# A change to a kernel

A Trainium2 kernel in Tile. Each change is traced through the code before it is run; then its result is given, and at the end why.

## The inputs

From the reference program:

~~~python
D_MODEL = 2048
BATCH = 1
SEQ = 512
DEPTH = 1
DEC_BATCH = 8
DEC_SEQ = 1
PAST_LEN = 4096
PAGE_SIZE = 128
MIX_WIDTH = D_MODEL
DN_WIDTH = MIX_WIDTH // 2
DN_HEADS = 8
DN_HEAD_DIM = DN_WIDTH // DN_HEADS
CONV_W = 4
CHUNK = 64
POOL_WIDTH = MIX_WIDTH - DN_WIDTH
POOL_WINDOWS = (2, 4, 8, 16)
N_POOL_GROUPS = len(POOL_WINDOWS)
POOL_GROUP = POOL_WIDTH // N_POOL_GROUPS
POOL_BUF = max(POOL_WINDOWS) - 1
D_FF = -(-8 * D_MODEL // (3 * 256)) * 256
IN_COLS = 4 * DN_WIDTH + 2 * DN_HEADS + POOL_WIDTH
EPS = 1e-6
kernel_name = "hymba_gdn_pool_decoder_step"
_drawn_inputs = setup_inputs
def setup_inputs(seed: int = 0) -> dict:
    key = jax.random.key(seed)
    ks = jax.random.split(key, 20)
    f32 = jnp.float32
    def nrm(k, shape, scale):
        return jax.random.normal(k, shape, f32) * scale
    x_prompt = nrm(ks[0], (BATCH, SEQ, D_MODEL), 1.0)
    x_sample = nrm(ks[1], (DEC_BATCH, DEC_SEQ, D_MODEL), 1.0)
    state_delta = nrm(ks[2], (DEPTH, DEC_BATCH, DN_HEADS, DN_HEAD_DIM, DN_HEAD_DIM), DN_HEAD_DIM ** -0.5)
    state_conv = nrm(ks[3], (DEPTH, DEC_BATCH, CONV_W - 1, 3 * DN_WIDTH), 1.0)
    state_pool = nrm(ks[4], (DEPTH, DEC_BATCH, POOL_BUF, POOL_WIDTH), 1.0)
    norm_mix = 1.0 + nrm(ks[5], (DEPTH, D_MODEL), 0.02)
    w_in = nrm(ks[6], (DEPTH, D_MODEL, IN_COLS), D_MODEL ** -0.5)
    conv_w = nrm(ks[7], (DEPTH, CONV_W, 3 * DN_WIDTH), CONV_W ** -0.5)
    a_log = jnp.log(jax.random.uniform(ks[8], (DEPTH, DN_HEADS), f32, 1.0, 16.0))
    dt = jnp.exp(jax.random.uniform(ks[9], (DEPTH, DN_HEADS), f32, math.log(1e-3), math.log(1e-1)))
    dt_bias = dt + jnp.log(-jnp.expm1(-dt))
    dn_norm = 1.0 + nrm(ks[10], (DEPTH, DN_HEAD_DIM), 0.02)
    w_pool = nrm(ks[11], (DEPTH, N_POOL_GROUPS, POOL_GROUP, POOL_GROUP), POOL_GROUP ** -0.5)
    pool_scale = 1.0 + nrm(ks[12], (DEPTH, POOL_WIDTH), 0.1)
    w_out = nrm(ks[13], (DEPTH, MIX_WIDTH, D_MODEL), (2 * DEPTH * MIX_WIDTH) ** -0.5)
    norm_ffn = 1.0 + nrm(ks[14], (DEPTH, D_MODEL), 0.02)
    w_gate_up = nrm(ks[15], (DEPTH, D_MODEL, 2 * D_FF), D_MODEL ** -0.5)
    w_down = nrm(ks[16], (DEPTH, D_FF, D_MODEL), (2 * DEPTH * D_FF) ** -0.5)
    norm_final = 1.0 + nrm(ks[17], (D_MODEL,), 0.02)
    return {"x_prompt": x_prompt, "x_sample": x_sample,
            "state_delta": state_delta, "state_conv": state_conv, "state_pool": state_pool,
            "norm_mix": norm_mix, "w_in": w_in, "conv_w": conv_w, "a_log": a_log,
            "dt_bias": dt_bias, "dn_norm": dn_norm, "w_pool": w_pool, "pool_scale": pool_scale,
            "w_out": w_out, "norm_ffn": norm_ffn, "w_gate_up": w_gate_up, "w_down": w_down,
            "norm_final": norm_final}
def setup_inputs(seed=0):
    import zlib
    import numpy as np
    out = dict(_drawn_inputs(seed))
    spreads = {}
    factors = {'dn_norm': 8.0, 'norm_ffn': 5.457, 'norm_final': 2.816}
    for name, (base, spread) in spreads.items():
        noise = np.random.default_rng([zlib.crc32(name.encode()), seed]).standard_normal(out[name].shape)
        drawn = base * np.exp(spread * noise) if base else spread * noise
        out[name] = __import__('jax').numpy.asarray(drawn.astype(out[name].dtype))
    for name, factor in factors.items():
        out[name] = (out[name] * factor).astype(out[name].dtype)
    return out
~~~

## The kernel

This version passes the check below. Parts that the changes do not touch are left out, as marked.

~~~python
from contextlib import ExitStack
import concourse.bass as bass
import concourse.tile as tile
from concourse import mybir
from concourse._compat import with_exitstack
from concourse.masks import make_identity
F32 = mybir.dt.float32
F32R = mybir.dt.float32r
I32 = mybir.dt.int32
AF = mybir.ActivationFunctionType
ALU = mybir.AluOpType
AX = mybir.AxisListType
PSUM = bass.MemoryType.PSUM
DRAM = bass.MemoryType.DRAM
P = 128
D = 2048
KT = D // P
NB = 8
SEQ = 512
NTOK = NB + SEQ
# ... lines 21 to 24 left out
EPS = 1e-6
POOLBUF = 15
CHUNKS = ((0, 264), (264, 520))
HALF = NTOK // 2
FP = FT // 2
SIZES = (7, 7, 8)
HG = 8
BUFS = {
    "ext": 2, "y": 1, "ys": 2, "g3": 3, "junk": 1, "ss": 2, "rr": 2, "nb": 1, "u": 1, "tm": 2, "xt_": 1, "uu": 2,
    "qts": 1, "fq": 2, "aq": 1, "vs": 1, "R": 2, "W": 2, "S": 2, "so": 2, "ro": 2, "s0": 2, "s2": 1, "kd": 4, "st": 2,
}
SKEW = 3
AHEAD = 2000
# ... lines 38 to 40 left out
    def add(self, task, track=0, delay=0):
# ... lines 42 to 56 left out
def decoder_kernel(ctx, tc, x_prompt, x_sample, state_delta, state_conv, state_pool, norm_mix, w_in,
# ... lines 58 to 61 left out
    te, act, dve, pool, sp = nc.tensor, nc.scalar, nc.vector, nc.gpsimd, nc.sync
    const = ctx.enter_context(tc.tile_pool(name="const", bufs=1))
    dram = ctx.enter_context(tc.tile_pool(name="dram", bufs=1, space=DRAM))
    ps_mm = ctx.enter_context(tc.tile_pool(name="ps_mm", bufs=3, space=PSUM))
    ps_dn = ctx.enter_context(tc.tile_pool(name="ps_dn", bufs=5, space=PSUM))
    wpl = ctx.enter_context(tc.tile_pool(name="wpl", bufs=3))
    xs_ = ExitStack()
    xpl = xs_.enter_context(tc.tile_pool(name="xpl", bufs=1))
    mpl = ctx.enter_context(tc.tile_pool(name="mpl", bufs=1, side="right"))
    c1s = ExitStack()
    c1 = c1s.enter_context(tc.tile_pool(name="c1", bufs=1, side="right"))
    def pst():
        return ps_dn.tile([P, 512], F32, tag="dn", name="dn")
    ident = const.tile([P, P], F32, name="ident")
    make_identity(nc, ident)
    ones = const.tile([P, P], F32, name="ones")
    pool.memset(ones, 1.0)
    triu = c1.tile([P, P], F32, name="triu")
    pool.affine_select(out=triu, in_=ones, compare_op=ALU.is_ge, fill=0.0, base=0,
                       pattern=[[1, P]], channel_multiplier=-1)
    stril = c1.tile([P, P], F32, name="stril")
    pool.affine_select(out=stril, in_=ones, compare_op=ALU.is_gt, fill=0.0, base=0,
                       pattern=[[-1, P]], channel_multiplier=1)
    mneg = c1.tile([P, P], F32, name="mneg")
# ... lines 86 to 88 left out
    striu = c1.tile([P, P], F32, name="striu")
    pool.affine_select(out=striu, in_=ones, compare_op=ALU.is_gt, fill=0.0, base=0,
                       pattern=[[1, P]], channel_multiplier=-1)
    i32 = c1.tile([P, 32], F32, name="i32")
    s32 = c1.tile([P, 32], F32, name="s32")
    for q in range(4):
        r = slice(32 * q, 32 * q + 32)
        pool.tensor_copy(i32[r, :], ident[r, r])
# ... lines 97 to 100 left out
    pool.memset(epst, EPS)
    xh = xpl.tile([P, KT, NTOK], F32R, name="xh")
    xl = xpl.tile([P, KT, NTOK], F32R, name="xl")
    mixa = mpl.tile([P, 8, NTOK], F32, name="mixa")
    mixb = mpl.tile([P, 8, NTOK], F32, name="mixb")
    mix = [mixa[:, k, :] for k in range(8)] + [mixb[:, k, :] for k in range(8)]
    xhk = [xh[:, k, :] for k in range(KT)]
    xlk = [xl[:, k, :] for k in range(KT)]
    xs_d = dram.tile([KT, P, NTOK], F32, name="xs_d")
    h_d = dram.tile([KT, P, NTOK], F32, name="h_d")
    a_d = dram.tile([FP, P, 8, HALF], F32, name="a_d")
    weave = Weave()
    def granule(view, k0, n, mcols, parts=None):
        raw = wpl.tile([P, HG * P], F32, tag="raw", name="raw")
        hi = wpl.tile([P, HG * P], F32R, tag="hi", name="hi")
        lo = wpl.tile([P, HG * P], F32R, tag="lo", name="lo")
        f = n * mcols
        def load():
            sp.dma_start(raw[:, :f].rearrange("p (k c) -> p k c", k=n), view[:, k0:k0 + n, :])
        def cut(eng):
            if eng is act:
                act.copy(hi[:, :f], raw[:, :f])
            else:
                dve.tensor_tensor(lo[:, :f], raw[:, :f], hi[:, :f].bitcast(F32), op=ALU.subtract)
        if parts is None:
            with tc.high_priority(offset=AHEAD):
# ... lines 127 to 129 left out
        else:
            parts.append((load, cut))
        return (hi[:, :f].rearrange("p (k c) -> p k c", k=n),
                lo[:, :f].rearrange("p (k c) -> p k c", k=n))
    def weights(view, K, parts=None):
# ... lines 135 to 138 left out
        for n in sizes:
            hi, lo = granule(view, k0, n, P, parts)
# ... lines 141 to 144 left out
    def accumulators():
        return [ps_mm.tile([P, c1 - c0], F32, tag="mm", name="mm") for c0, c1 in CHUNKS]
    def step(acc, w, hi, lo, ci, k):
        c0, c1 = CHUNKS[ci]
        wh, wl = w[k]
        te.matmul(acc[ci], wh, hi[k][:, c0:c1], start=(k == 0), stop=False)
        te.matmul(acc[ci], wh, lo[k][:, c0:c1], start=False, stop=False)
        te.matmul(acc[ci], wl, hi[k][:, c0:c1], start=False, stop=(k == len(w) - 1))
    def product(w, hi, lo, evict, acc=None, done=0, skew=SKEW):
        K = len(w)
        acc = acc or accumulators()
        def finish(ci):
            with tc.high_priority(offset=AHEAD):
                evict(ci, *CHUNKS[ci], acc[ci])
        for i in range(K + skew):
            if i < K:
                if i >= done:
                    step(acc, w, hi, lo, 0, i)
                if i == K - 1:
                    finish(0)
            if i >= skew:
                step(acc, w, hi, lo, 1, i - skew)
# ... lines 167 to 170 left out
    def split(hi, lo, src):
        act.copy(hi, src)
        dve.tensor_tensor(lo, src, hi.bitcast(F32), op=ALU.subtract)
    def part(hk, half, k0=0, k1=8):
        return (mixa, mixb)[hk][:, k0:k1, HALF * half:HALF * half + HALF]
    def subtract(dst, a, b, eng=dve):
        n = dst.shape[1]
        for r in (slice(0, n // 2), slice(n // 2, n)):
            eng.tensor_tensor(dst[:, r, :], a[:, r, :], b[:, r, :], op=ALU.subtract)
    def mixed(k0, k1):
        b11, t1, b21, b22 = (part(hk, half, k0, k1) for hk in range(2) for half in range(2))
        subtract(b22, b22, t1)
        subtract(b21, b21, b22)
        subtract(t1, b22, b11, pool)
    def pow_mhalf(out, src):
        n = src.shape[0]
        pool.tensor_tensor(out, src, mhalf[:n, :src.shape[1]], op=ALU.pow)
    def rsqrt_wide(r, v, t):
        act.activation(t, v, AF.Sqrt)
        dve.reciprocal(r, t)
        dve.tensor_tensor(t, v, r, op=ALU.mult)
        dve.tensor_tensor(t, t, r, op=ALU.mult)
        dve.tensor_scalar(t, t, -0.5, 1.5, op0=ALU.mult, op1=ALU.add)
        dve.tensor_tensor(r, r, t, op=ALU.mult)
    def win_view(c0):
# ... lines 196 to 202 stand in the diff
    def nmix(k):
        return prm[:, 96 + k:97 + k]
    def nffn(k):
        return prm[:, 112 + k:113 + k]
    def nfin(k):
        return prm[:, 128 + k:129 + k]
    def pscale(k):
        return prm[:, 144 + k:145 + k]
    dnw = prm[:, 152:153]
    with tc.tile_pool(name="ph0", bufs=2) as ph0, tc.high_priority(offset=10 * AHEAD), tc.manual_schedule():
        pr1 = ph0.tile([P, P], F32, name="pr1", bufs=1)
# ... lines 214 to 220 stand in the diff
            return slice(NB + P * (ti - 1), NB + P * ti) if ti else slice(0, NB)
        def square_sums(ti, eng, cols=slice(0, D), j=0):
            src, out = xts[ti][:, cols], ss0[:, 2 * ti + j:2 * ti + j + 1]
            sq = ph0.tile([P, D], mybir.dt.bfloat16, name=f"sq{j}", bufs=1)[:, :src.shape[1]]
            if eng is act:
                act.activation(sq, src, AF.Square, accum_out=out)
            else:
                dve.scalar_tensor_tensor(sq, src, 1.0, src, op0=ALU.mult, op1=ALU.mult, accum_out=out)
        def roots(ti, parts=1):
            s, r = ss0[:, 2 * ti:2 * ti + 1], rs0[:, ti:ti + 1]
            if parts == 2:
                dve.tensor_tensor(s, s, ss0[:, 2 * ti + 1:2 * ti + 2], op=ALU.add)
            dve.tensor_scalar(s, s, 1.0 / D, EPS, op0=ALU.mult, op1=ALU.add)
            pow_mhalf(r, s)
        def spread(ti):
            dg = ph0.tile([P, P], F32, name="dg")
            dve.tensor_scalar(dg, ident, rs0[:, ti:ti + 1], None, op0=ALU.mult)
            pb = pst()
            te.matmul(pb[:, :P], ones, dg, start=True, stop=True)
            return pb
        def rows(ti, pb):
            dve.tensor_copy(rb[:, span(ti)], pb[:, :P])
        class Block:
            def __init__(self, ti, kg):
                self.ti, self.kg = ti, kg
                self.half = (mixa, mixb)[kg // 2]
                self.raw = self.half[:, 4 * (kg % 2):4 * (kg % 2) + 4, span(ti)]
                self.hi = xh[:, 4 * kg:4 * kg + 4, span(ti)]
                self.lo = xl[:, 4 * kg:4 * kg + 4, span(ti)]
            def turn(self):
                self.pt = pt = pst()
                for kk in range(4):
                    k = 4 * self.kg + kk
                    te.transpose(pt[:, kk * P:(kk + 1) * P], xts[self.ti][:, k * P:(k + 1) * P], ident)
            def fetch(self):
# ... lines 256 to 264 stand in the diff
                eng.tensor_tensor(self.lo, self.xm, self.hi.bitcast(F32), op=ALU.subtract)
        def load_x(ti):
            sp.dma_start(xts[ti], x_prompt[0][P * (ti - 1):P * ti, :])
        load_x(1)
        sp.dma_start(pr1[96:112, :], norm_mix[0].rearrange("(t p) -> t p", p=P))
        sp.dma_start(pr1[112:128, :], norm_ffn[0].rearrange("(t p) -> t p", p=P))
        sp.dma_start(pr1[0:96, :], conv_w[0].rearrange("i (t p) -> (i t) p", p=P))
        load_x(2)
        sp.dma_start(xts[0], x_sample.rearrange("b s (k p) -> (b s k) p", p=P))
        parts = []
# ... lines 275 to 284 stand in the diff
        sp.dma_start(pr2[24:25, :], dn_norm[0:1, :])
        sp.dma_start(adt[:, 0:H], a_log[0:1, :].broadcast_to([P, H]))
        sp.dma_start(adt[:, H:2 * H], dt_bias[0:1, :].broadcast_to([P, H]))
        pool.affine_select(out=sel, in_=ones[:, 0:NB], compare_op=ALU.is_ge, fill=0.0, base=0,
                           pattern=[[-KT, NB]], channel_multiplier=1)
        pool.affine_select(out=sel, in_=sel, compare_op=ALU.is_ge, fill=0.0, base=KT - 1,
                           pattern=[[KT, NB]], channel_multiplier=-1)
        ptp = pst()
        te.transpose(ptp[:, 0:128], pr1, ident)
        dve.tensor_copy(prm[:, 0:128], ptp[:, 0:128])
        acc_first, acc_second = accumulators(), accumulators()
        B = [Block(ti, kg) for ti in (1, 2) for kg in range(4)]
        B += [Block(ti, kg) for ti, kg in ((3, 0), (3, 1), (4, 0), (4, 1), (3, 2), (4, 2), (3, 3), (4, 3))]
        def first(ci, k0, k1):
            for k in range(k0, k1):
                step(acc_first, w_first, xhk, xlk, ci, k)
        def second(ci, k0, k1):
            for k in range(k0, k1):
                step(acc_second, w_second, xhk, xlk, ci, k)
# ... lines 304 to 436 stand in the diff
    HB = H * NB
    u_d = dram.tile([HB, P], F32, name="u_d")
    kns = const.tile([P, H, NB], F32, name="kns")
    sgb = const.tile([P, 2, H, NB], F32, name="sgb")
    with ExitStack() as p1:
        p1.enter_context(tc.manual_schedule(engines={mybir.EngineType.PE}))
        gt = p1.enter_context(tc.tile_pool(name="gt", bufs=1))
        d1 = p1.enter_context(tc.tile_pool(name="d1", bufs=1))
        def d1tile(tag, shape, name, dtype=F32):
            return d1.tile(shape, dtype, tag=tag, name=name, bufs=BUFS[tag])
# ... lines 447 to 452 left out
                        x[1] += n
                        return x[0][:, x[1] - n:x[1]]
                raise ValueError(n)
            return take
        gcs = gt.tile([P, NCH, H], F32, name="gcs")
        negc = gt.tile([P, NCH, H], F32, name="negc")
        edec = gt.tile([P, NCH, H], F32, name="edec")
        egl = gt.tile([P, NCH, H], F32, name="egl")
# ... lines 461 to 466 stand in the diff
                pa = pst()[:32, :c1 - c0]
                for k in range(KT):
                    te.matmul(pa, wba[:, k, :], xh[:, k, c0:c1], start=(k == 0), stop=False)
# ... lines 470 to 476 stand in the diff
                te.transpose(pt[:, 32 * c:32 * c + 32], bas[:, NB + P * c:NB + P * (c + 1)], ident[:32, :32])
            pt2 = pst()
            te.transpose(pt2[:NB, 0:32], bas[:, 0:NB], ident[:32, :32])
            bt2 = take(160).rearrange("p (c j) -> p c j", c=5)
            dve.memset(bt2[:, 4, :], 0.0)
            dve.tensor_copy(bt2[:, 0:4, :], pt[:, 0:128].rearrange("p (c j) -> p c j", c=4))
            dve.tensor_copy(bt2[:NB, 4, :], pt2[:NB, 0:32])
            bt = take(80).rearrange("p (c j) -> p c j", c=5)
# ... lines 485 to 497 left out
            dve.tensor_tensor(ax, bt[:, :, 8:16], db.rearrange("p (o h) -> p o h", o=1).broadcast_to([P, 5, H]),
# ... lines 499 to 512 left out
            dve.scalar_tensor_tensor(gtok, ax, -1.0, al.rearrange("p (o h) -> p o h", o=1).broadcast_to([P, 5, H]),
# ... lines 514 to 519 left out
            te.matmul(pg[:, 64:96], ones, g4, start=True, stop=True)
# ... lines 521 to 536 left out
            dve.tensor_tensor(ds_, es.rearrange("p a (h o) -> p (a h) o", o=1).broadcast_to([NB, 2 * H, NB]),
                              ident[:NB, :NB].rearrange("p (o b) -> p o b", o=1).broadcast_to([NB, 2 * H, NB]),
# ... lines 539 to 541 left out
            te.matmul(pe_[:, 0:128], ones[:NB, :], ds_.rearrange("p a b -> p (a b)"), start=True, stop=True)
# ... lines 543 to 545 left out
        ccs = gt.tile([P, NB, 24], F32, name="ccs")
        ccp = gt.tile([P, 3, 24], F32, name="ccp")
        pcs = gt.tile([P, NB, 8], F32, name="pcs")
# ... lines 549 to 552 left out
        def load_rows(rows, tags):
            out = []
            r0 = 0
            for tag in tags:
                n = min(rows.shape[0] - r0, SEQ)
                if n < P:
                    nt = d1tile(tag, [P, P], "nt")
                    sp.dma_start(nt[:n, :], rows[r0:r0 + n, :])
                    out.append((r0, [nt[:n, :]]))
                else:
                    n = n // P * P
                    nt = d1tile(tag, [P, NCH, P], "nt")
                    sp.dma_start(nt[:, :n // P, :], rows[r0:r0 + n, :].rearrange("(j p) c -> p j c", p=P))
# ... lines 566 to 568 left out
        def turned(dst, pieces):
            for r0, tiles in pieces:
                pt = pst()
                n = 0
                for t in tiles:
                    m = t.shape[0]
                    te.transpose(pt[:, n:n + m], t, ident[:m, :m])
                    n += m
                dve.tensor_copy(dst[:, r0:r0 + n], pt[:, :n])
                yield 1
        def states():
            take = scratch("u", "nb")
            sct = take(576).rearrange("p (b i t) -> p b i t", b=NB, i=3)
            conv_rows = load_rows(state_conv[0].rearrange("b i (t p) -> (b i t) p", p=P), ("uu", "R"))
            pool_rows = load_rows(state_pool[0].rearrange("b j (t p) -> (b j t) p", p=P), ("uu", "xt_", "R"))
# ... lines 584 to 586 left out
            for i in range(3):
                wv = prm[:, i * 24:(i + 1) * 24].rearrange("p (t o) -> p t o", o=1).broadcast_to([P, 24, NB])
# ... lines 589 to 621 left out
            return a.rearrange("p (c j) -> p c j", c=NCH)
        def bc3(a):
            return a.rearrange("p (c o) -> p c o", o=1).broadcast_to([P, NCH, P])
        def ck(c):
            return slice(P * c, P * (c + 1))
        def qkv_tile(sec, h, out, w=None, acc=None, done=0):
            t = sec * 8 + h
            ext = d1tile("ext", [P, 3 + SEQ], "ext")
# ... lines 630 to 639 stand in the diff
                for ci, (c0, c1) in enumerate(CHUNKS):
                    evict(ci, c0, c1, acc[ci])
            y = d1tile("y", [P, SEQ], "y")
            dve.tensor_scalar(y, ext[:, 0:SEQ], cw(0, t), None, op0=ALU.mult)
            for i in range(1, 4):
                dve.scalar_tensor_tensor(y, ext[:, i:i + SEQ], cw(i, t), y, op0=ALU.mult, op1=ALU.add)
            act.activation(out, y, AF.Silu)
            pool.tensor_copy(ccp[:, :, t], ext[:, SEQ:SEQ + 3])
        def decay(h):
            gcb = d1tile("g3", [P, SEQ], "gcb")
            sp.dma_start(gcb, gcr_d[h:h + 1, :].broadcast_to([P, SEQ]))
            dm = d1tile("g3", [P, SEQ], "dm")
            for c in range(NCH):
                dve.scalar_tensor_tensor(dm[:, ck(c)], gcb[:, ck(c)], gcs[:, c, h:h + 1], mneg,
                                         op0=ALU.subtract, op1=ALU.min)
# ... lines 655 to 660 left out
        def keys(h):
            kT, nn = mixb[:, h % 4, 0:SEQ], mixb[:, 4 + h % 4, 0:SEQ]
# ... lines 663 to 668 left out
            for c in range(NCH):
                te.transpose(ktp[:, ck(c)], kT[:, ck(c)], ident)
            ss = d1tile("ss", [P, NCH], "ss")
            squares(ktp, ss)
            dve.tensor_scalar(ss, ss, EPS, None, op0=ALU.add)
            rr = d1tile("rr", [P, NCH], "rr")
            pow_mhalf(rr, ss)
# ... lines 676 to 686 left out
            for q in range(4):
                r = slice(32 * q, 32 * q + 32)
                sp.dma_start(nd_d[h, q].rearrange("c s j -> s c j"), nn3[r, :, r])
            for q in range(4):
                r = slice(32 * q, 32 * q + 32)
                pool.memset(nn3[r, :, r], 0.0)
        def eliminate(b):
            hs = slice(4 * b, 4 * b + 4)
# ... lines 695 to 700 left out
            for t in range(31, 0, -1):
# ... lines 702 to 704 left out
                dve.tensor_tensor(tv, nb[:, 0:t, t:t + 1].broadcast_to([64, t, w]),
                                  u[:, t:t + 1, t:32].broadcast_to([64, t, w]), op=ALU.mult)
                dve.tensor_tensor(u[:, 0:t, t:32], u[:, 0:t, t:32], tv, op=ALU.subtract)
# ... lines 708 to 712 left out
        def delta(h, qT, vT):
            kT, nn, kd = mixb[:, h % 4, 0:SEQ], mixb[:, 4 + h % 4, 0:SEQ], kds[h]
# ... lines 715 to 719 left out
            qts = d1tile("qts", [P, SEQ], "qts")
            dve.tensor_tensor(qts, qT, gcb, op=ALU.mult)
# ... lines 722 to 725 left out
            act.copy(xt_, xp)
            qtp = pst()
            for c in range(NCH):
                te.transpose(qtp[:, ck(c)], qT[:, ck(c)], ident)
            ss = d1tile("ss", [P, NCH], "ss")
            squares(qtp, ss)
            dve.tensor_scalar(ss, ss, EPS, None, op0=ALU.add)
            fq = d1tile("fq", [P, NCH], "fq")
            pow_mhalf(fq, ss)
# ... lines 735 to 738 left out
            for it in range(3):
# ... lines 740 to 742 left out
                nxt = d1tile("uu", [P, SEQ], "uu")
# ... lines 744 to 753 left out
                if it == 1:
                    vtp = pst()
                    for c in range(NCH):
                        te.transpose(vtp[:, ck(c)], vT[:, ck(c)], ident)
# ... lines 758 to 762 left out
            for c in range(NCH):
# ... lines 764 to 776 left out
                act.copy(W, wp[:, 0:P])
# ... lines 778 to 783 left out
                else:
                    dve.scalar_tensor_tensor(S2, S, egl[:, c, h:h + 1], dp[:, 0:P], op0=ALU.mult, op1=ALU.add)
                    te.matmul(op_[:, ck(c)], qts[:, ck(c)], S, start=True, stop=False)
# ... lines 787 to 795 left out
            dve.tensor_scalar(so, so, 1.0 / P, EPS, op0=ALU.mult, op1=ALU.add)
            pow_mhalf(ro, so)
# ... lines 798 to 801 left out
        def gate(h, on):
            otp = pst()
            for c in range(NCH):
                te.transpose(otp[:, ck(c)], on[:, ck(c)], ident)
            yield 1
            dve.scalar_tensor_tensor(mix[h][:, NB:NTOK], otp, dnw, mix[h][:, NB:NTOK], op0=ALU.mult, op1=ALU.mult)
        smp = {}
        def sample_norms():
# ... lines 810 to 812 left out
            dve.tensor_tensor(ys, ccs.rearrange("p b t -> p t b"),
                              prm[:, 72:96].rearrange("p (t o) -> p t o", o=1).broadcast_to([P, 24, NB]), op=ALU.mult)
            dve.tensor_tensor(ys, ys, scv, op=ALU.add)
            act.activation(kqs[:, :, :, 1], ys[:, 0:8, :], AF.Silu)
            act.activation(kqs[:, :, :, 0], ys[:, 8:16, :], AF.Silu)
            act.activation(vsm, ys[:, 16:24, :], AF.Silu)
            kk, qq = kqs[:, :, :, 0], kqs[:, :, :, 1]
            sq = take(192).rearrange("p (a h b) -> p a h b", a=3, h=H)
            pool.tensor_tensor(sq[:, 0], kk, kk, op=ALU.mult)
            pool.tensor_tensor(sq[:, 1], qq, qq, op=ALU.mult)
            pool.tensor_tensor(sq[:, 2], kk, qq, op=ALU.mult)
            yield 8
            pn = pst()
            te.matmul(pn[:, 0:192], ones, sq.rearrange("p a h b -> p (a h b)"), start=True, stop=True)
            nv = take(128)
            dve.tensor_scalar(nv, pn[:, 0:128], EPS, None, op0=ALU.add)
# ... lines 829 to 833 left out
            dve.tensor_tensor(kns, kk, rn[:, 0:64].rearrange("p (h b) -> p h b", h=H), op=ALU.mult)
            smp["kq"] = take(2 * HB)
        def sample_product(h):
            pk = pst()
            for hf in range(2):
                s0 = d1tile("uu", [P, 4, P], "s0")
# ... lines 840 to 845 left out
        def sample_out():
# ... lines 847 to 856 left out
            dve.tensor_tensor(us, vv, ks, op=ALU.subtract)
# ... lines 858 to 865 left out
            te.matmul(po[:, 0:HB], ones, t1, start=True, stop=True)
            ov, ro = take(HB), take(HB)
            dve.tensor_scalar(ov, po[:, 0:HB], 1.0 / P, EPS, op0=ALU.mult, op1=ALU.add)
            rsqrt_wide(ro, ov, take(HB))
            dve.tensor_tensor(ro, ro, qs, op=ALU.mult)
            dve.scalar_tensor_tensor(mixa[:, :, 0:NB], ro.rearrange("p (h b) -> p h b", h=H), dnw, mixa[:, :, 0:NB],
                                     op0=ALU.mult, op1=ALU.mult)
            pu = pst()
            te.transpose(pu[:HB, 0:P], us, ident)
# ... lines 875 to 878 left out
        def conv_out():
            for half in range(2):
                pt = pst()
                te.transpose(pt[:96, 0:P], ccs[:, 4 * half:4 * half + 4, :].rearrange("p b t -> p (b t)"), ident)
                st = d1tile("st", [P, P], "st")
                dve.tensor_copy(st[:96, :], pt[:96, 0:P])
                for b in range(4):
                    act.dma_start(nc_sample[0, 4 * half + b, 2, :].rearrange("(t p) -> t p", p=P),
                                 st[24 * b:24 * b + 24, :])
                yield 1
            pt = pst()
            te.transpose(pt[:72, 0:P], ccp.rearrange("p j t -> p (j t)"), ident)
            st = d1tile("st", [P, P], "st")
            dve.tensor_copy(st[:72, :], pt[:72, 0:P])
            sp.dma_start(nc_prompt[0, 0].rearrange("j (t p) -> (j t) p", p=P), st[:72, :])
# ... lines 894 to 900 stand in the diff
            gi = t // 2
            win = 2 << gi
            w = weights(win_view(4112 + t * P), KT)
            pe0 = d1tile("s0", [P, 528], "pe0")
# ... lines 905 to 914 stand in the diff
            d = 1
            while d < win:
                lo = 15 - (win - 2 * d)
                nxt = d1tile("g3", [P, 528], "pes")
                dve.tensor_tensor(nxt[:, lo:527], cur[:, lo:527], cur[:, lo - d:527 - d], op=ALU.add)
                cur = nxt
                d *= 2
            dve.tensor_tensor(cur[:, 15:15 + win - 1], cur[:, 15:15 + win - 1], rcnt[:, gi, 0:win - 1], op=ALU.mult)
            pw = d1tile("s2", [P, NTOK], "pw")
            dve.scalar_tensor_tensor(pw[:, NB:NTOK], cur[:, 15:527], 1.0 / win, pe0[:, 15:527],
                                     op0=ALU.mult, op1=ALU.subtract)
            dve.tensor_tensor(pw[:, 0:NB], spv[:, :, t], pcs[:, :, t], op=ALU.add)
            dve.scalar_tensor_tensor(pw[:, 0:NB], pw[:, 0:NB], 1.0 / win, pcs[:, :, t],
                                     op0=ALU.mult, op1=ALU.subtract)
            hi, lo = operands(t)
            split(hi, lo, pw)
        def pool_mix(gi, dh, dl):
            hi, lo = granule(wpv[:, gi], 0, 2, 256)
            yield 1
            for mo in range(2):
                w = [(hi[:, k, mo * P:(mo + 1) * P], lo[:, k, mo * P:(mo + 1) * P]) for k in range(2)]
                m = 8 + 2 * gi + mo
                for ci, (c0, c1) in enumerate(CHUNKS):
                    acc = {ci: pst()[:, :c1 - c0]}
                    for k in range(2):
                        step(acc, w, dh, dl, ci, k)
                    with tc.high_priority(offset=AHEAD):
                        act.activation(mix[m][:, c0:c1], acc[ci], AF.Copy, scale=pscale(m - 8))
                    yield 1
        def pool_out():
            pt = pst()
            te.transpose(pt[:64, 0:P], pcs.rearrange("p b t -> p (b t)"), ident)
            st = d1tile("st", [P, P], "st")
            dve.tensor_copy(st[:64, :], pt[:64, 0:P])
# ... lines 949 to 951 left out
            pt = pst()
            te.transpose(pt[:120, 0:P], pcp.rearrange("p j t -> p (j t)"), ident)
            st = d1tile("st", [P, P], "st")
            dve.tensor_copy(st[:120, :], pt[:120, 0:P])
            sp.dma_start(np_prompt[0, 0].rearrange("j (t p) -> (j t) p", p=P), st[:120, :])
        def qv_tiles(h):
            utf = utfs[h % 2].rearrange("p a c j -> p (a c) j")
            for q in range(4):
                r = slice(32 * q, 32 * q + 32)
# ... lines 961 to 967 left out
        for b in range(2):
            for h in range(4 * b, 4 * b + 4):
                qkv_tile(1, h, mixb[:, h % 4, 0:SEQ],
                         *{0: (w_first, acc_first, KT), 1: (w_second, acc_second, 8)}.get(h, ()))
# ... lines 972 to 986 left out
        def operands(t):
            gi = t // 2
            if gi not in splits:
                tags = ("ext", "ext") if gi == 3 else (("aq", "vs"), ("qts", "xt_"))[gi % 2]
                dh = [d1tile(x, [P, NTOK], "dh", F32R) for x in tags]
                dl = [d1tile("kd", [P, NTOK], "dl", F32R) for _ in range(2)]
# ... lines 993 to 1000 left out
        subtract(part(0, 1), part(0, 1), part(0, 0))
        for k in order[:14]:
            split(xhk[k], xlk[k], mix[k])
        w = weights(w_out[0].rearrange("(k p) c -> p k c", p=P)[:, :, 8 * P:9 * P], KT)
        acc_out = [ps_mm.tile([P, HALF], F32, tag="mm", name="mm") for _ in range(3)]
        def step_out(i, half):
            k = order[i]
            (wh, wl), c = w[k], slice(HALF * half, HALF * half + HALF)
            acc = acc_out[2 if half else k // 8]
            start, stop = i == 0 or not half and i == 8, i == KT - 1 or not half and i == 7
            te.matmul(acc, wh, xhk[k][:, c], start=start, stop=False)
            te.matmul(acc, wh, xlk[k][:, c], start=False, stop=False)
            te.matmul(acc, wl, xhk[k][:, c], start=False, stop=stop)
        for i in range(KT + SKEW):
            if i == 14:
                weave.finish(1)
                for k in order[14:]:
                    split(xhk[k], xlk[k], mix[k])
            if i < KT:
# ... lines 1020 to 1026 left out
    def stacked(name, bufs=1, side="left"):
        stack = ExitStack()
        return stack, stack.enter_context(tc.tile_pool(name=name, bufs=bufs, side=side, reuse_waits="tile"))
# ... lines 1030 to 1034 left out
    sqa = p2a.tile([P, NTOK], F32, name="sqa")
    rb2 = p2a.tile([P, NTOK], F32, name="rb2")
# ... lines 1037 to 1041 left out
    forms = {"B11": (xh[:, 0:8, 0:HALF], xl[:, 0:8, 0:HALF]), "B21": (xh[:, 8:16, 0:HALF], xl[:, 8:16, 0:HALF]),
             "B22": (xh[:, 8:16, HALF:], xl[:, 8:16, HALF:]), "T1": (xh[:, 0:8, HALF:], xl[:, 0:8, HALF:]),
# ... lines 1044 to 1049 left out
    fb = mixb.rearrange("p k c -> p (k c)")
    quarters = mixa[:, 0:4, :].rearrange("p k c -> p (k c)").rearrange("p (q c) -> p q c", q=8)
    rows = [mix[m] for m in (4, 5, 10, 11, 12, 13, 14, 15)]
    def load_raw(src, t=None):
        if t is None:
            t = wpl.tile([P, HG * P], F32, tag="raw", name="raw")
# ... lines 1056 to 1058 left out
    def cut_raw(raw, pool_=wpl):
        n = raw.shape[1]
        hi = pool_.tile([P, HG * P], F32R, tag="hi", name="hi")[:, :n]
        lo = pool_.tile([P, HG * P], F32R, tag="lo", name="lo")[:, :n]
        act.copy(hi, raw)
        dve.tensor_tensor(lo, raw, hi.bitcast(F32), op=ALU.subtract)
        return [x.rearrange("p (k c) -> p k c", c=P) for x in (hi, lo)]
    def passes(acc, w, form, start=True, stop=True, ks=None):
        (wh, wl), (xf, xg) = w, forms[form]
        for k in ks or range(wh.shape[1]):
            te.matmul(acc, wh[:, k, :], xf[:, k, :], start=start and k == 0, stop=False)
            te.matmul(acc, wh[:, k, :], xg[:, k, :], start=False, stop=False)
            te.matmul(acc, wl[:, k, :], xf[:, k, :], start=False, stop=stop and k == wh.shape[1] - 1)
    class Pair:
        def __init__(self, view, out):
            self.view, self.out, self.raw, self.w, self.bank, self.between = view, out, {}, {}, {}, {}
        def load(self, name, t=None):
            self.raw[name] = load_raw(self.view(int(name[1]) - 1, int(name[2]) - 1), t)
        def cut(self, name, pool_=wpl):
            self.w[name] = cut_raw(self.raw[name], pool_)
        def add(self, name):
            r = self.raw
            a, b, dst, op = {"S3": ("A11", "A21", "A21", ALU.subtract), "S2": ("A22", "S3", "A22", ALU.subtract),
                             "S1": ("S2", "A11", "A11", ALU.add), "S4": ("A12", "S2", "A12", ALU.subtract)}[name]
# ... lines 1083 to 1093 left out
        def combine(self, n):
            m1, u2, u3 = (cm[:, q, :] for q in range(3))
            b = self.bank
            if n == "M1":
                act.copy(m1, b[n])
# ... lines 1099 to 1109 left out
        def plain(self, hook):
# ... lines 1111 to 1115 left out
            for i in range(2):
                act.copy(cm[:, i, :], a[i])
# ... lines 1118 to 1157 left out
    def gate_out(i, half, a, b):
        c = slice(HALF * half, HALF * half + HALF)
        dve.tensor_tensor(sg[:, i, c], a, b, op=ALU.add)
        act.activation(sg[:, i, c], sg[:, i, c], AF.Silu)
# ... lines 1162 to 1170 left out
    def to_dram(fp):
        q = quarters
        pool.tensor_tensor(q[:, 4:8:2, :], q[:, 1:4:2, :], q[:, 0:2, :], op=ALU.subtract)
        pool.tensor_tensor(q[:, 5, :], q[:, 3, :], q[:, 4, :], op=ALU.subtract)
# ... lines 1175 to 1194 left out
    def roots(half):
        pn = pst()
        for j, t0 in enumerate((0, P, HALF - P)):
            te.matmul(pn[:, 2 * j:2 * j + 2], sqa[:, HALF * half + t0:HALF * half + t0 + P], ones[:, 0:2],
                      start=True, stop=True)
        sv = p2a.tile([P, 3], F32, tag="sv", name="sv")
        rv = p2a.tile([P, 3], F32, tag="rv", name="rv")
        dve.tensor_scalar(sv, pn[:, 0:6].rearrange("p (j o) -> p j o", o=2)[:, :, 0], 1.0 / D, EPS,
                          op0=ALU.mult, op1=ALU.add)
        pow_mhalf(rv, sv)
        return rv
# ... lines 1206 to 1210 left out
    def spread(half, dg):
        pb = pst()[:, :HALF]
        te.matmul(pb, ones, dg, start=True, stop=True)
        act.copy(rb2[:, HALF * half:HALF * half + HALF], pb)
# ... lines 1215 to 1218 left out
    def normed(hk, half, k0, k1, eng=dve):
        x, rb = part(hk, half, k0, k1), rb2[:, HALF * half:HALF * half + HALF]
# ... lines 1221 to 1225 left out
        hi, lo = forms[name]
# ... lines 1227 to 1282 left out
    for half, c in enumerate(halves):
# ... lines 1284 to 1325 left out
        dve.tensor_tensor(x, x, acc, op=ALU.add)
# ... lines 1327 to 1333 left out
    for half in range(2):
# ... lines 1335 to 1421 left out
    def second(step):
        if step == 0:
            gu[2].load("A22")
            cut_form("T4", part(1, 0))
            gu[2].load("A21", fb[:, 0:1024])
        elif step == 1:
            gu[2].load("A12")
        elif step == 2:
            gu[2].cut("A11")
            gu[2].add("S3")
        elif step == 3:
            gu[2].cut("A22")
        else:
            gu[2].cut("S3")
            gu[2].add("S2")
# ... lines 1437 to 1440 left out
    def fetch(name, part_):
        n = SIZES[part_]
        staged[name] = []
        for r in range(0, n, 2):
            k = min(2, n - r)
            if part_ == 0:
                st = rows[len(spare) % len(rows)]
                spare.append(name)
            else:
                st = stage[-1][1].tile([P, NTOK], F32, tag="st", name="st", bufs=7)
            st = st.rearrange("p (k c) -> p k c", k=2)[:, 0:k, :]
            fp = sum(SIZES[:part_]) + r
            pool.dma_start(st, a_d[fp:fp + k, :, QUARTER.index(name), :].rearrange("k p c -> p k c"))
            staged[name].append((r, st))
# ... lines 1455 to 1457 left out
        hi, lo = forms[name]
# ... lines 1459 to 1463 left out
    def squares(now=False):
        if ready and (now or ready[0][3] < clock[0]):
            m, c0, c1, _ = ready.pop(0)
            x = mix[m][:, c0:c1]
            first = m == 2 * ORDER[0]
# ... lines 1469 to 1477 left out
    def down_pair(part_, mp):
        q0, q1 = sum(SIZES[:part_]), sum(SIZES[:part_ + 1])
        def out(i, half, a, b):
            m, c0 = 2 * mp + i, HALF * half
# ... lines 1482 to 1490 left out
    ORDER = (3, 2, 5, 6, 7, 4, 0, 1)
# ... lines 1492 to 1496 left out
    def turn(events, p, r21, part_=0):
        for x in events:
            if x[0] == "+":
                p.load(x[1:], r21 if x == "+A21" else None)
            elif x[0] in "A-":
                p.cut(x.strip("-"))
            elif x[0] == "S":
                p.add(x)
            elif x[0] == "<":
                fetch(x[1:], part_)
            else:
                fill(x, part_)
# ... lines 1509 to 1548 left out
    def tokens(t, r, kgs=range(4)):
# ... lines 1550 to 1552 left out
        for kg in kgs:
            pt = pst()[:NT]
# ... lines 1555 to 1637 left out
~~~

## The check

Each version is built for the chip and then run in the instruction-level simulator with its race detector on. The run must end, and the outputs must be finite and agree with the reference within bounds. A version can fail by a data race, a semaphore race, a deadlock, NaN or inf, wrong values, a read of memory that it has not written, or a refusal by the build. The simulator fills memory that was never written with NaN and refuses most reads of bytes that still belong to an earlier tile. Tile gives a tile its slot at its first write; tiles of one tag take their slots in the order in which the code first writes them, while other ready work may be reordered; a deadlock over slots is found when the kernel is built.

## Change 1, to the kernel above

~~~diff
--- before.py
+++ after.py
@@ -196,7 +196,7 @@
         return w_in[0].rearrange("(k p) c -> p k c", p=P)[:, :, c0:c0 + P]
     prm = const.tile([P, 160], F32, name="prm")
     wba_raw = c1.tile([P, KT, 16], F32, name="wba_raw")
-    wba = c1.tile([P, KT, 32], F32R, name="wba")
+    rb = c1.tile([P, NTOK], F32, name="rb")
     adt = c1.tile([P, 2 * H], F32, name="adt")
     def cw(i, t):
         return prm[:, i * 24 + t:i * 24 + t + 1]
@@ -214,7 +214,6 @@
         pr2 = ph0.tile([32, P], F32, name="pr2", bufs=1)
         ss0 = ph0.tile([P, 10], F32, name="ss0", bufs=1)
         rs0 = ph0.tile([P, 8], F32, name="rs0", bufs=1)
-        rb = ph0.tile([P, NTOK], F32, name="rb", bufs=1)
         sel = ph0.tile([P, NB], F32, name="sel", bufs=1)
         xts = [ph0.tile([P, D if ti else P], F32, name=f"xt{ti}", bufs=1) for ti in range(5)]
         def span(ti):
@@ -256,9 +255,9 @@
                 act.copy(self.raw, self.pt.rearrange("p (k c) -> p k c", k=4))
             def norm(self):
                 self.xm = ph0.tile([P, 4, P], F32, name="xm", bufs=4)
-                for kk in range(4):
-                    dve.scalar_tensor_tensor(self.xm[:, kk, :], self.raw[:, kk, :], nmix(4 * self.kg + kk),
-                                             rb[:, span(self.ti)], op0=ALU.mult, op1=ALU.mult)
+                w = prm[:, 96 + 4 * self.kg:100 + 4 * self.kg].rearrange("p (k o) -> p k o", o=1)
+                dve.tensor_tensor(self.xm, self.pt.rearrange("p (k c) -> p k c", k=4), w.broadcast_to([P, 4, P]),
+                                  op=ALU.mult)
             def high(self):
                 act.copy(self.hi, self.xm)
             def low(self, eng):
@@ -275,10 +274,10 @@
         w_first = weights(win_view(1024), KT, parts)
         w_second = weights(win_view(1024 + P), KT, parts)
         parts[0][0]()
+        parts[1][0]()
         load_x(3)
-        parts[1][0]()
+        parts[2][0]()
         load_x(4)
-        parts[2][0]()
         sp.dma_start(wba_raw, w_in[0].rearrange("(k p) c -> p k c", p=P)[:, :, 4096:4112])
         sp.dma_start(pr2[0:16, :], norm_final.rearrange("(t p) -> t p", p=P))
         sp.dma_start(pr2[16:24, :], pool_scale[0].rearrange("(t p) -> t p", p=P))
@@ -304,133 +303,95 @@
         def spill(kg):
             half, r = (mixa, mixb)[kg // 2], slice(4 * (kg % 2), 4 * (kg % 2) + 4)
             sp.dma_start(xs_d[4 * kg:4 * kg + 4].rearrange("k p c -> p k c"), half[:, r, :])
-        square_sums(1, act, slice(0, D // 2), 0)
-        square_sums(1, dve, slice(D // 2, D), 1)
-        B[0].turn()
-        B[1].turn()
-        B[0].fetch()
-        roots(1, 2)
-        B[1].fetch()
-        square_sums(0, act, slice(0, P))
-        square_sums(2, act)
-        B[2].turn()
-        pb = spread(1)
-        rows(1, pb)
-        B[3].turn()
-        B[2].fetch()
-        sb = ph0.tile([P, P], F32, name="sb", bufs=1)
-        dve.tensor_scalar(sb, ones, ss0[:, 0:1], None, op0=ALU.mult)
-        B[0].norm()
-        roots(2)
-        pb = pst()
-        te.matmul(pb[:, :NB], sb, sel, start=True, stop=True)
-        dve.tensor_scalar(rb[:, 0:NB], pb[:, :NB], 1.0 / D, EPS, op0=ALU.mult, op1=ALU.add)
-        pow_mhalf(rb[:, 0:NB], rb[:, 0:NB])
-        B[3].fetch()
-        pt0 = pst()
-        te.transpose(pt0[:, 0:P], xts[0], ident)
+        def cut_weights(i):
+            parts[i][1](act)
+            parts[i][1](dve)
+        def samples():
+            pt0 = pst()
+            te.transpose(pt0[:, 0:P], xts[0], ident)
+            v = pt0[:, 0:P].rearrange("p (b k) -> p k b", k=KT)
+            xms = ph0.tile([P, KT, NB], F32, name="xms", bufs=1)
+            dve.tensor_tensor(xms, v, prm[:, 96:112].rearrange("p (k o) -> p k o", o=1).broadcast_to([P, KT, NB]),
+                              op=ALU.mult)
+            act.copy(xh[:, :, 0:NB], xms)
+            for half in range(2):
+                act.copy((mixa, mixb)[half][:, :, 0:NB], v[:, 8 * half:8 * half + 8, :])
+            dve.tensor_tensor(xl[:, :, 0:NB], xms, xh[:, :, 0:NB].bitcast(F32), op=ALU.subtract)
+        def sample_roots():
+            square_sums(0, act, slice(0, P))
+            sb = ph0.tile([P, P], F32, name="sb", bufs=1)
+            dve.tensor_scalar(sb, ones, ss0[:, 0:1], None, op0=ALU.mult)
+            pb = pst()
+            te.matmul(pb[:, :NB], sb, sel, start=True, stop=True)
+            dve.tensor_scalar(rb[:, 0:NB], pb[:, :NB], 1.0 / D, EPS, op0=ALU.mult, op1=ALU.add)
+            pow_mhalf(rb[:, 0:NB], rb[:, 0:NB])
+        for i in range(4):
+            B[i].turn()
+        LOW = (dve, pool, pool, dve, dve, pool, dve, pool)
+        for i in range(4):
+            B[i].norm()
+            B[i].fetch()
+            B[i].high()
+            if i:
+                B[i - 1].low(LOW[i - 1])
         B[4].turn()
-        B[1].norm()
-        B[0].high()
-        for half in range(2):
-            act.copy((mixa, mixb)[half][:, :, 0:NB],
-                     pt0[:, 0:P].rearrange("p (b k) -> p k b", k=KT)[:, 8 * half:8 * half + 8, :])
+        samples()
+        B[4].norm()
+        B[4].high()
+        B[3].low(LOW[3])
+        B[4].low(LOW[4])
         B[5].turn()
-        pb = spread(2)
+        cut_weights(0)
         B[4].fetch()
-        B[2].norm()
-        B[1].high()
-        B[0].low(pool)
-        B[5].fetch()
-        B[6].turn()
-        B[3].norm()
-        B[1].low(pool)
-        B[2].high()
-        rows(2, pb)
-        B[6].fetch()
-        B[7].turn()
-        B[3].high()
-        B[7].fetch()
-        B[4].norm()
-        B[3].low(pool)
-        B[2].low(dve)
-        parts[0][1](act)
-        B[5].norm()
-        B[4].high()
-        B[4].low(pool)
-        B[5].high()
-        xms = ph0.tile([P, KT, NB], F32, name="xms", bufs=1)
-        for half in range(2):
-            r = slice(8 * half, 8 * half + 8)
-            dve.tensor_tensor(xms[:, r, :], (mixa, mixb)[half][:, :, 0:NB],
-                              prm[:, 96 + 8 * half:104 + 8 * half].rearrange("p (k o) -> p k o", o=1)
-                              .broadcast_to([P, 8, NB]), op=ALU.mult)
-        dve.tensor_tensor(xms, xms, rb[:, 0:NB].rearrange("p (o b) -> p o b", o=1).broadcast_to([P, KT, NB]),
-                          op=ALU.mult)
-        act.copy(xh[:, :, 0:NB], xms)
-        parts[0][1](dve)
-        B[6].norm()
-        B[6].high()
-        B[5].low(pool)
-        dve.tensor_tensor(xl[:, :, 0:NB], xms, xh[:, :, 0:NB].bitcast(F32), op=ALU.subtract)
-        first(0, 0, 4)
-        square_sums(3, act)
-        roots(3)
-        for i in range(8, 12):
-            B[i].turn()
-        pb3 = spread(3)
-        B[7].norm()
-        parts[1][1](act)
-        B[7].high()
-        B[6].low(pool)
-        parts[1][1](dve)
-        B[7].low(dve)
-        rows(3, pb3)
-        B[8].fetch()
-        B[9].fetch()
+        for i in (5, 6, 7):
+            if i < 7:
+                B[i + 1].turn()
+            B[i].norm()
+            B[i].high()
+            B[i].low(LOW[i])
+            B[i].fetch()
+            if i == 5:
+                first(0, 0, 4)
+        first(0, 4, 8)
+        cut_weights(1)
+        B[8].turn()
+        first(0, 8, 12)
+        B[9].turn()
+        first(0, 12, 16)
+        sample_roots()
+        square_sums(1, act)
+        roots(1)
+        cut_weights(2)
+        for i in range(8, 16):
+            B[i].norm()
+            B[i].high()
+            B[i].fetch()
+            if i + 2 < 16:
+                B[i + 2].turn()
+            B[i].low((dve, pool)[i % 2])
+            if i == 8:
+                second(0, 0, 8)
+                parts[3][0]()
+            if i == 10:
+                first(1, 0, 4)
+                square_sums(2, act)
+                roots(2)
+            if i == 12:
+                first(1, 4, 8)
+            if i == 13:
+                square_sums(3, act)
+                roots(3)
+            if i == 14:
+                first(1, 8, 12)
+        cut_weights(3)
         square_sums(4, act)
-        B[10].fetch()
-        B[8].norm()
-        B[8].high()
-        B[9].norm()
         roots(4)
-        B[12].turn()
-        first(0, 4, 8)
-        parts[2][1](act)
-        B[11].fetch()
-        B[9].high()
-        pb4 = spread(4)
-        B[13].turn()
-        B[8].low(pool)
-        parts[2][1](dve)
-        rows(4, pb4)
-        B[9].low(pool)
-        first(0, 8, 12)
-        B[12].fetch()
-        B[13].fetch()
-        first(0, 12, 16)
-        for i in range(10, 19):
-            if i < 16:
-                B[i].norm()
-            if i + 4 < 16:
-                B[i + 4].turn()
-                B[i + 4].fetch()
-            if i == 11:
-                second(0, 0, 4)
-            if i == 13:
-                second(0, 4, 8)
-            if 11 <= i < 17:
-                B[i - 1].high()
-            if 12 <= i < 18:
-                B[i - 2].low((dve, pool, pool)[i % 3])
-            if i in (14, 16, 17, 18):
-                first(1, 4 * (i - 15) if i > 14 else 0, 4 * (i - 14) if i > 14 else 4)
-        split(wba[:, :, 0:16], wba[:, :, 16:32], wba_raw)
-        for kg in (2, 3, 0, 1):
+        for ti in range(1, 4):
+            rows(ti, spread(ti))
+        first(1, 12, 16)
+        rows(4, spread(4))
+        for kg in range(4):
             spill(kg)
-        parts[3][0]()
-        parts[3][1](act)
-        parts[3][1](dve)
         ptq = pst()
         te.transpose(ptq[:, 0:25], pr2[:25, :], ident[:25, :25])
         dve.tensor_copy(prm[:, 128:153], ptq[:, 0:25])
@@ -461,6 +422,8 @@
         btok = gt.tile([P, 5, H], F32, name="btok")
         gcr_d = dram.tile([H, SEQ], F32, name="gcr_d")
         def gates():
+            wba = d1tile("uu", [P, KT, 32], "wba", F32R)
+            split(wba[:, :, 0:16], wba[:, :, 16:32], wba_raw)
             take = scratch("aq", "g3")
             bas = d1tile("s0", [32, NTOK], "bas")
             for c0, c1 in CHUNKS:
@@ -470,7 +433,7 @@
                     te.matmul(pa, wba[:, k, :], xl[:, k, c0:c1], start=False, stop=(k == KT - 1))
                     if k % 4 == 3:
                         yield 1
-                dve.tensor_copy(bas[:, c0:c1], pa)
+                dve.tensor_tensor(bas[:, c0:c1], pa, rb[:32, c0:c1], op=ALU.mult)
             yield 2
             pt = pst()
             for c in range(NCH):
@@ -630,10 +593,10 @@
             pool.memset(ext[:, 0:3], 0.0)
             def evict(ci, c0, c1, acc):
                 if ci == 0:
-                    act.copy(ext[:, 3:3 + 256], acc[:, NB:264])
-                    act.copy(ccs[:, :, t], acc[:, 0:NB])
+                    dve.tensor_tensor(ext[:, 3:3 + 256], acc[:, NB:264], rb[:, NB:264], op=ALU.mult)
+                    dve.tensor_tensor(ccs[:, :, t], acc[:, 0:NB], rb[:, 0:NB], op=ALU.mult)
                 else:
-                    act.copy(ext[:, 3 + 256:3 + 512], acc)
+                    dve.tensor_tensor(ext[:, 3 + 256:3 + 512], acc, rb[:, c0:c1], op=ALU.mult)
             if done < KT:
                 product(w or weights(win_view(sec * 1024 + h * P), KT), xhk, xlk, evict, acc, done)
             else:
@@ -894,7 +857,8 @@
         def z_tile(h):
             w = weights(win_view(3072 + h * P), KT)
             def evict(ci, c0, c1, acc):
-                act.activation(mix[h][:, c0:c1], acc, AF.Silu)
+                dve.tensor_tensor(mix[h][:, c0:c1], acc, rb[:, c0:c1], op=ALU.mult)
+                act.activation(mix[h][:, c0:c1], mix[h][:, c0:c1], AF.Silu)
             product(w, xhk, xlk, evict)
         wpv = w_pool[0].rearrange("g (k p) c -> p g k c", p=P)
         def pool_tile(t, operands):
@@ -905,10 +869,10 @@
             pool.memset(pe0[:, 0:15], 0.0)
             def evict(ci, c0, c1, acc):
                 if ci == 0:
-                    act.copy(pe0[:, 15:15 + 256], acc[:, NB:264])
-                    act.copy(pcs[:, :, t], acc[:, 0:NB])
+                    dve.tensor_tensor(pe0[:, 15:15 + 256], acc[:, NB:264], rb[:, NB:264], op=ALU.mult)
+                    dve.tensor_tensor(pcs[:, :, t], acc[:, 0:NB], rb[:, 0:NB], op=ALU.mult)
                 else:
-                    act.copy(pe0[:, 15 + 256:15 + 512], acc)
+                    dve.tensor_tensor(pe0[:, 15 + 256:15 + 512], acc, rb[:, c0:c1], op=ALU.mult)
             product(w, xhk, xlk, evict)
             pool.tensor_copy(pcp[:, :, t], pe0[:, 512:527])
             cur = pe0
~~~

### Trace

1. Hunks in order.
- `wba` leaves `c1`. `rb` [P, 520] F32 enters `c1` and leaves `ph0`.
- `norm` becomes one `tensor_tensor` from `self.pt` (PSUM, tag "dn") with a broadcast slice of `prm`, without `rb`.
- SP order: `parts[1][0]()` and `parts[2][0]()` move ahead of `load_x(3)` and `load_x(4)`.
- The phase-0 body is rewritten: turn/norm/fetch/high/low order, `samples`, `sample_roots`, weight cuts, `first`/`second`, late root rows, spills.
- `gates` takes `wba` from `d1` tag "uu", splits it there, and scales `bas` by `rb[:32]`.
- `qkv_tile`, `z_tile` and `pool_tile` scale by `rb` at eviction, now on DVE.

2. Algebra. Before, the operand was x·nmix·rb. Now it is x·nmix, and column c of the product is multiplied by rb[c]. The row scale depends on the token only, so it commutes with the sum over k. Are all consumers of the phase-1 `xh`/`xl` scaled? Printed readers: `gates` (`bas`), `qkv_tile` (both chunks, and `ccs`), `z_tile` (before Silu), `pool_tile` (`pe0`, `pcs`). In `gates` the 32 output rows are hi and lo halves; both get the same factor, so their later sum keeps it. The later `split(xhk[k], xlk[k], mix[k])` overwrites the operands. No printed consumer is left unscaled.

3. Eviction shapes. Chunk 0: acc is 264 wide; `acc[:, NB:264]` is 256, `rb[:, NB:264]` is 256, target `ext[:, 3:259]` is 256. The sample part is 8 against 8 into `ccs[:, :, t]`. Chunk 1: acc 256, `rb[:, 264:520]` 256. `bas[:, c0:c1]` and `pa` have 32 rows, as has `rb[:32]`. Each DVE instruction has one PSUM input and one SBUF input; the Trainium skill's PSUM page forbids only a second PSUM tensor input. Outputs are fp32 in SBUF. All are legal.

4. `norm`. For kg=3, `prm[:, 108:112]` becomes [P,4,1], broadcast to [P,4,128]; `pt` as (k c) is [P,4,128]. `prm[:, 0:128]` is written by `dve.tensor_copy(prm[:, 0:128], ptp[:, 0:128])` earlier on DVE, and `pr1` rows 96:112 hold `norm_mix`. Now ACT (`fetch`) and DVE (`norm`) both read the bank of `pt`. Could they collide? The skill's PSUM page says reads against reads collide too. These are accesses of one tile on two engines, and Tile's bank tracker serialises any same-bank pair of engines within a tensor. The same covers `pt0`, read by `dve.tensor_tensor(xms, v, ...)` and by `act.copy`. Closed.

5. PSUM slots of "dn", five. `ptp` takes one and B[0..3] four, all five. B[4].turn follows the copy of `ptp` and all readers of B0..B3, so every release precedes it in program order. Then `pt0`, B5; at i=5 B6, at i=6 B7. B8 and B9 come next, `sample_roots` takes a third. At i=8, B8 is normed and fetched, then B10 is turned: at most three. The last trips turn B15 at i=13. No slot waits on a later instruction. `xm` has four buffers; at most two are live (B3 and B4, between `B[4].norm()` and `B[3].low`).

6. Operand coverage before the matmuls. `first(0,0,4)` at i=5 needs columns 0:264 for k 0..3: samples (written by `samples`), ti=1 from B0, ti=2 from B4, both lowered. `first(0,4,8)` follows B5; k 8..15 follow B6 and B7. Chunk 1: `first(1,0,4)` at i=10 needs B8=(3,0) and B10=(4,0); `first(1,4,8)` at i=12 needs B9 and B11; `first(1,8,12)` at i=14 needs B12 and B13; `first(1,12,16)` follows B14 and B15. In each trip `B[i].low` stands before the tests. Complete.

7. Weight slots, three of each tag for four granules. `cut_weights(0)` precedes `first(0,0,4)`; cut 1 precedes `first(0,8,12)`; cut 2 precedes `second(0,0,8)`, which uses k 0..7 of the second weight, granule 2. `parts[3][0]()` at i=8 needs a raw slot, freed by cut 0. `cut_weights(3)` writes the fourth hi/lo, which needs granule 0 fully read: `first(0,..8)` and `first(1,4,8)` at i=12 are earlier. Is the fourth granule wrongly waiting on `first(1,12,16)`? That reads granule 1, not granule 0. No cycle.

8. "mm" has three banks for four accumulators. First writes: acc_first[0], acc_second[0] at i=8, acc_first[1] at i=10. acc_second[1] comes in `product` for h=1, after h=0 is evicted. `done=8` matches `second(0,0,8)`. The groups lie in different banks, so one `first_mm` clears no other group's bits.

9. Writers of `rb`. Columns 0:8 by `sample_roots`: `sb` times `sel` sums the 16 rows of each sample, then scale and pow. Columns 8:520 by `rows` for ti 1..4, with `roots(1..4)` all before the matching `spread`. `ss0` columns 2, 4, 6, 8 each get the whole D sum, so the default `parts=1` is right. Every byte is written before the first eviction. `rb` lives in `c1`; its close is left out, yet `ph0` ending no longer matters.

10. Spills. All sixteen fetches and the sample copies into mix precede `spill(0..3)`. The rows hold raw x, as before; `z_tile` writes `mix[h]` later and Tile orders that after the DMA. The in-place Silu depends on its own DVE write. Good.

11. `wba` in "uu": 16·32·4 = 2048 bytes, the size of [P,512] F32, so the slot does not grow. "uu" has two slots. `states` loads conv rows (576 rows: 512 in "uu", 64 in "R") and pool rows (960 rows: 512 again in "uu"). That makes three "uu" tiles with `wba`. Would it deadlock? If `gates` and `states` alternate on PE, whose order is manual, a `states` transpose could wait for the release of `wba` while the remaining `gates` matmuls stand behind it. If the tasks run one after the other, the third tile simply waits for finished work. The weaver's body and the lines that add the tasks are left out; this stays open, a real risk.

12. `wba_raw` is loaded by SP in phase 0 and lies in `c1`, so the split at the head of `gates` reads written bytes; `split` writes hi columns 0:16 and lo columns 16:32, the full tile.

13. Space. `c1` grows from 2048 to 2080 bytes for the swap, 32 bytes per partition; `ph0` shrinks by 2080 and also loses `sq1`. The phase-1 total cannot be formed, and the growth is small.

14. Weighing. Slots, coverage and scale are consistent in the printed lines. The riskiest new access is `wba` in tag "uu" beside `states`; no printed line closes it, only the sequencing of the unseen tasks can. The riskiest access that does close is the evictions' read of `rb`, closed by `rows(4, spread(4))` before phase 1. The forecast is a pass, with deadlock as the main alternative.

Verdict before the run: it passes the check (chance of passing: 73 in 100).

### Result

The version deadlocked.

~~~text
DeadlockException: Deadlock detected!
Tile hi_829 (needed by I-832, InstTensorCopy from kernel.py::122) is waiting for a slot of tag 'hi' (without tag= or offset=, a tile's tag is its name) of pool 'wpl' (bufs=3); all of that tag's slots are held by hi_149, hi_152, hi_823.
Tile wba_586 (needed by I-587, InstTensorCopy from kernel.py::172) is waiting for a slot of tag 'uu' of pool 'd1' (bufs=2); all of that tag's slots are held by nt_576, nt_580.
Tile raw_1214 (needed by I-1217, InstDMACopy from kernel.py::119) is waiting for a slot of tag 'raw' (without tag= or offset=, a tile's tag is its name) of pool 'wpl' (bufs=3); all of that tag's slots are held by raw_1004, raw_1010, raw_828.
Tile ext_1002 (needed by I-1003, InstMemset from kernel.py::593) is waiting for a slot of tag 'ext' (without tag= or offset=, a tile's tag is its name) of pool 'd1' (bufs=2); all of that tag's slots are held by ext_569, ext_820.
If the tiles on a line above must be live at the same time, raise bufs= for their tag or give some of them another tag.
  line 1598, in kernel: with _tile.TileContext(nc) as tc:
~~~

## Trying a fix

Step 11 found this fault: `wba_586` waits for tag "uu", held by `nt_576` and `nt_580`, the row tiles of `states`; the other three lines likely follow from the stalled PE. `wba` needs a slot no early task holds: "qts" first serves `delta`, which needs the gates.

~~~diff
--- before.py
+++ after.py
@@ -423,5 +423,5 @@
         gcr_d = dram.tile([H, SEQ], F32, name="gcr_d")
         def gates():
-            wba = d1tile("uu", [P, KT, 32], "wba", F32R)
+            wba = d1tile("qts", [P, KT, 32], "wba", F32R)
             split(wba[:, :, 0:16], wba[:, :, 16:32], wba_raw)
             take = scratch("aq", "g3")
~~~

With `wba` in "qts", the two slots of "uu" serve `states` as before the change, and `gates` can start at once. The 2048-byte tile fits a slot that already takes [P, NTOK] of 2080 bytes, so space does not grow. "qts" has one slot: a left-out `scratch` call naming it before `gates` ends could deadlock again. A later fault, hidden until now, is the other risk; a pass is likely. Chance of passing: 83 in 100.

The patched version passed the check.

The run confirms that moving `wba` from "uu" to "qts" removes the deadlock; the patched version was not run on a chip. The patch cures the fault for the check and keeps the rest of the change. In "qts", with one slot, the next tile of that tag must wait for the last read of `wba`. That "qts" first serves `delta` rests on left-out lines: `operands` takes the tag too, and the call of `delta` and those of `pool_tile`, which calls `operands`, with any left-out `scratch` calls, are not printed. Step 11 found the tag and the count, but not the direction of the wait that the message reports.

## Why change 1 failed

The rule comes from the stated Tile behaviour: a tile takes its slot at its first write, tiles of one tag in code order, and a slot is freed only after its holder's last use. With PE in manual order, at least one holder's last use must not stand behind a reader of the waiting tile. Before the change `wba` had its own memory in `c1`, so `split` waited for no slot of "uu".

On a chip. The build stops while the instructions are being ordered, so no program exists and nothing reaches a chip.

The trace in hindsight. Step 11 found the contested tag and counted three tiles for two slots, but described the reverse of the cycle that occurred: there a `states` transpose waits for the release of `wba`. In the message `wba` waits for the row tiles of `states`, whose transposes on PE must then stand behind the `gates` matmuls that read `wba`. Step 11 stopped at "this stays open, a real risk", and step 14 still forecast a pass, leaning on "the sequencing of the unseen tasks".

The printed code spoke against tasks that run one after the other. `gates` yields after every fourth k and `turned` yields after every piece, so both are written to be woven into other PE work, and `manual_schedule` keeps PE from stepping around a blocked matmul. `load_rows` issues its loads in `states` before any transpose there, so if `states` starts first, `wba` is the third tile. The missing fact, the start order, is in left-out lines; the message shows the outcome, with both row tiles holding the slots.

Step 14's "no printed line closes it" should have ranked the deadlock above a pass. The deciding counts in steps 11 and 13 hold: 2048 bytes for `wba` and 32 bytes of growth in `c1`.

To carry over. When a change moves a dedicated tile into a shared tag, list every tile of that tag, above all in tasks that yield to one another. Then check, wherever all slots of that tag are held, that at least one holder's last use does not wait, through its data or behind an instruction on an engine with a manual order, for the tile that is itself waiting for a slot of that tag.
